# A change to a kernel

A Trainium2 kernel in raw Bass. Each change is traced through the code before it is run; then its result is given, and at the end why.

## The inputs

From the reference program:

~~~python
D_MODEL = 1024
BATCH = 1
SEQ = 256
DEPTH = 2
CHUNK = 64
N_MIXERS = 2
HEAD_SIZE = 64
N_HEADS = D_MODEL // HEAD_SIZE
D_FF = 4 * D_MODEL
CONV_WIDTH = 3
D_DECAY_LORA = 64
D_AAA_LORA = 64
D_MV_LORA = 32
D_GATE_LORA = 160
N_CONV_LAYERS = (DEPTH + 1) // 2
N_RWKV_LAYERS = DEPTH // 2
N_VRES = max(N_RWKV_LAYERS - 1, 0)
N_MOD = 6
NORM_EPS = 1e-6
GN_EPS = 64e-5
Q_BLOCK = 128
HEAD_DIM = 64
A_HEADS = D_MODEL // HEAD_DIM
A_KV_HEADS = 4
IDX_HEADS = 8
IDX_DIM = 64
TOPK_MAX = 256
B_HEADS = D_MODEL // HEAD_DIM
D_FF_2 = 4 * D_MODEL
ROPE_THETA = 10000.0
EPS = 1e-6
N_A = DEPTH // 2
N_B = DEPTH - N_A
A_Q = A_HEADS * HEAD_DIM
A_KV = A_KV_HEADS * HEAD_DIM
A_QI = IDX_HEADS * IDX_DIM
A_IN = A_Q + 2 * A_KV + A_QI + IDX_DIM + IDX_HEADS
A_SPLITS = [A_Q, A_Q + A_KV, A_Q + 2 * A_KV, A_Q + 2 * A_KV + A_QI, A_Q + 2 * A_KV + A_QI + IDX_DIM]
B_QK = B_HEADS * HEAD_DIM
B_KV_IN = 2 * B_QK + B_HEADS
_drawn_inputs = setup_inputs
def setup_inputs(seed=0):
    out = dict(first_inputs(seed))
    for name, value in second_inputs(seed + 1).items():
        if name != "x":
            out[name + "_2"] = value
    return out
def setup_inputs(seed=0):
    import zlib
    import numpy as np
    out = dict(_drawn_inputs(seed))
    spreads = {}
    factors = {'rw_w1': 6.603,
     'rw_w2': 5.769,
     'rw_a0': 2.797,
     'rw_a1': 3.127,
     'rw_a2': 2.884,
     'rw_ln_w': 2.964,
     'rw_ln_b': 4.306,
     'g_kv_2': 29.45,
     'g_attn_b_2': 28.976,
     'g_mlp_2': 4.816,
     'g_final_2': 30.468}
    for name, (base, spread) in spreads.items():
        noise = np.random.default_rng([zlib.crc32(name.encode()), seed]).standard_normal(out[name].shape)
        drawn = base * np.exp(spread * noise) if base else spread * noise
        out[name] = __import__('jax').numpy.asarray(drawn.astype(out[name].dtype))
    for name, factor in factors.items():
        out[name] = (out[name] * factor).astype(out[name].dtype)
    return out
~~~

## The kernel

This version passes the check below. Parts that the changes do not touch are left out, as marked.

~~~python
from contextlib import ExitStack
import concourse.bass as bass
import numpy as np
from concourse import mybir
ALU = mybir.AluOpType
ACT = mybir.ActivationFunctionType
F32 = mybir.dt.float32
F32R = mybir.dt.float32r
AX_X = mybir.AxisListType.X
P = 128
SEQ = 256
D = 1024
KT = D // P
QT = SEQ // P
FF = 4 * D
GROUPS = FF // D
HD = 64
HEADS = D // HD
# ... lines 19 to 27 left out
RD, RA, RG = 64, 64, 160
# ... lines 29 to 42 left out
CONST_COLS, CONST_AT = {}, [0]
# ... lines 44 to 50 left out
def constant_table():
    t = np.zeros((P, N_CONST), np.float32)
    def put(name, a):
        lo, hi = CONST_COLS[name]
# ... lines 55 to 84 left out
def build(nc, A, out):
    with ExitStack() as ctx:
        sems = {}
        def sem(name):
            if name not in sems:
                sems[name] = ctx.enter_context(nc.semaphore(name))
            return sems[name]
# ... lines 92 to 97 left out
        def at(name, shape, off, dt=F32):
            return nc.alloc_sbuf_tensor_at(name, shape, dt, offset=off)
        def new(name, shape, dt=F32):
            return at(name, shape, here(4 * int(np.prod(shape[1:]))), dt)
        FM = [P, KT, SEQ]
# ... lines 103 to 109 left out
        x = new("x", [P, QT, D])
# ... lines 111 to 115 left out
        tmp = new("tmp", FM)
        sq_off = top[0]
        sq = new("sq", FM)
        r_off = [here(FMB) for _ in range(6)]
        scr_off = here(26 * 1024)
# ... lines 121 to 123 left out
        const = [at(f"const{i}", [P, n], o) for i, (n, o) in enumerate(zip(part_cols, const_off))]
# ... lines 125 to 134 left out
        def c_(name):
            lo, hi = CONST_COLS[name]
            i = max(i for i in range(3) if CONST_AT[i] <= lo)
            return const[i][:, lo - CONST_AT[i]:hi - CONST_AT[i]]
        ident, mean_w, ones_w, head_ones, head_mean, rot_w = (c_(n) for n in ("ident", "mean", "ones", "head_ones", "head_mean", "rot"))
# ... lines 140 to 144 left out
        QUERY = (slice(0, P), slice(P, PACK))
        HALF = D // 2
        xs_sq, xs_rw = at("xs_sq", [P, QT, D], sq_off), at("xs_rw", [P, QT, D], r_off[2])
        junk_start, junk_later = at("junk_start", [P, 2, HALF], scr_off), at("junk_later", [P, 2, HALF], act_off[1])
# ... lines 149 to 151 left out
        gate_rows = [at(f"gate_row{i}", [P, D], o) for i, o in enumerate((sq_off + 4096, scr_off + 20 * 1024, sq_off + 4096, r_off[0]))]
        final_row, out_row = at("final_row", [P, D], r_off[0] + 4096), at("out_row", [P, D], r_off[0])
        vec_in = at("vec_in", [P, 3, P], scr_off + 8192)
        ada_off = act_off + [tmp_off] + r_off[0:5]
        ada_buf = [at(f"ada_buf{i}", [P, 2, D], o) for i, o in enumerate(ada_off)]
# ... lines 157 to 159 left out
        b_gate = at("b_gate", FM, scr_off + 16 * 1024)
        PADT = SEQ + 2
        u_pad = at("u_pad", [P, KT, PADT], scr_off)
        conv_y = at("conv_y", [P, 2, SEQ], scr_off + 8320)
        zf = [at(f"zf{i}", [P, 2, SEQ], scr_off + 12 * 1024 + 2048 * i) for i in range(2)]
        relu_b = [at(f"relu{i}", [P, 2, SEQ], scr_off + 16 * 1024 + 2048 * i) for i in range(2)]
        up_sum = [at(f"up_sum{i}", [P, 2, SEQ], scr_off + 16 * 1024 + 2048 * i) for i in range(2)]
        RW = [at(f"rw{i}", FM, r_off[i]) for i in range(6)]
        rw_r, rw_k, rw_v, rw_c, rw_a, rw_kk = RW
        lora1 = at("lora1", [P, KT, RD + RA + RG], scr_off)
# ... lines 170 to 177 stand in the diff
        ka_mix, ss_inv = at("ka_mix", FM, act_off[2]), at("ss_inv", FM, act_off[3])
        neg_ka = small[:, 40:48]
        rms_fin, rms_both, rms_square = (small[:, 48 + 2 * i:50 + 2 * i] for i in range(3))
        ss_f = small[:, 54:58].rearrange("p (a n) -> p a n", a=QT)
        root_row, sin_root, cos_root = (rstd[:, i, :] for i in range(3))
# ... lines 183 to 190 left out
        def scratch_new(name, shape):
            off = scr_off + next_at[1]
# ... lines 193 to 206 left out
        y_wkv, g_wkv = tmp, sq
# ... lines 208 to 214 left out
        vB_tok = at("vB_tok", [P, QT, D], r_off[2])
# ... lines 216 to 223 left out
        f_z = at("f_z", [P, SEQ], scr_off + 10 * 1024)
        f_e = at("f_e", [P, SEQ], scr_off + 11 * 1024)
        f_l = at("f_l", [P, SEQ], scr_off + 16 * 1024)
        f_cum = at("f_cum", [P, SEQ], scr_off + 17 * 1024)
        f_neg = at("f_neg", [P, SEQ], scr_off + 18 * 1024)
        b_f = at("b_f", [P, 1], scr_off + 24 * 1024)
        cum_q = at("cum_q", [P, QT, HEADS], scr_off + 24 * 1024 + 64)
        pair_bias = [at(f"pair_bias{i}", [P, 2, PACK], scr_off + 18 * 1024 + 3072 * i) for i in range(2)]
        pair_logit = [at(f"pair_logit{i}", [P, 2, PACK], r_off[5] + 3072 * i) for i in range(2)]
        pair_probs = [at(f"pair_probs{i}", [P, 2, PACK], scr_off + 3072 * i) for i in range(2)]
        pair_turned = at("pair_turned", [P, 2, 3, P], scr_off + 8192)
        pair_stat = [at(f"pair_stat{i}", [P, 3, QT, 2], scr_off + 11264 + 64 * i) for i in range(2)]
        out_tok = at("out_tok", [P, QT, D], scr_off)
        assert top[0] <= nc.sbuf_usable_end, (top[0], nc.sbuf_usable_end)
        acc = [ctx.enter_context(nc.psum_tensor(f"acc{i}", [P, 2, SEQ], F32)) for i in range(4)]
        un_pair = ctx.enter_context(nc.psum_tensor("un", [P, 2, 2, SEQ], F32))
        side_pair = ctx.enter_context(nc.psum_tensor("side", [P, 2, 2, SEQ], F32))
# ... lines 241 to 246 stand in the diff
                    3: (('bonus', 1),), 4: (('var', 2),), 6: (('bonus', 2),), 7: (('bonus', 3),)}
        GROUP_ACT = {0: (('square', 0),), 1: (('square', 1), ('root', 0)), 3: (('root', 1), ('square', 2)),
                     4: (('shift', 0),), 5: (('shift', 1), ('root', 2)), 7: (('shift', 2),), 9: (('shift', 3),)}
        GROUP_DVE = {0: (('center', 0), ('center', 1)), 1: (('bonus', 0),), 2: (('center', 2),), 3: (('bonus', 1),),
# ... lines 251 to 258 left out
        def cols(w, c0, n=UC, r0=0):
            return [(0, n, w[r0:r0 + D, c0:c0 + n].rearrange("(t p) n -> p t n", p=P))]
# ... lines 261 to 276 left out
        def add_mlp(w1, w2):
            first = len(units)
            for g in range(GROUPS):
                for j in range(UPD):
                    add(cols(w1, g * D + j * UC))
                add_wide(w2, g * D)
            return first
        w_in_a, w_kv = A["w_in_a_2"][0], A["w_kv_b_2"]
        U_CONV_IN = add_dense(A["conv_w_in"][0], 3 * D)
        U_CONV_OUT = add_wide(A["conv_w_out"][0])
        U_MLP = [add_mlp(A["mlp_w1"][0], A["mlp_w2"][0])]
        U_RWK = add_dense(A["rw_w_rkv"][0, 1], D)
        U_RWR = add_dense(A["rw_w_rkv"][0, 0], D)
        U_RWV = add_dense(A["rw_w_rkv"][0, 2], D)
        U_RWO = add_wide(A["rw_w_o"][0])
        U_MLP.append(add_mlp(A["mlp_w1"][1], A["mlp_w2"][1]))
        A_K, A_V, A_QI, A_KI = D, D + 256, D + 512, D + 1024
# ... lines 294 to 302 left out
        U_OA = add_wide(A["w_o_a_2"][0], 0, BY_ROWS)
        U_MLP.append(add_mlp(A["w_up_2"][0], A["w_down_2"][0]))
        U_F = add([(0, HEADS, cols(w_kv, 2 * D, HEADS)[0][2]), (HEADS, 32, cols(w_kv, 0, 32 - HEADS)[0][2])])
# ... lines 306 to 316 left out
        W_HALF = (slice(0, KT // 2), slice(KT // 2, KT))
# ... lines 318 to 342 left out
        const_in, const_b_in, x_loaded, vec_loaded, lora_loaded, bf_loaded = (sem(n) for n in ("const_in", "const_b_in", "x_loaded", "vec_loaded", "lora_loaded", "bf_loaded"))
# ... lines 344 to 399 left out
        for n, step in enumerate(wkv_prepare):
# ... lines 401 to 413 left out
        HEAD = (slice(0, HD), slice(HD, P))
        def pair_banks(p):
            return (acc[0], acc[1]) if p < PAIRS_BESIDE else (un[0], un[1])
        four_banks = (acc[3], acc[2], acc[3], un[0])
# ... lines 418 to 427 left out
        def _(sp):
            sp.dma_start(vec_in[:, 0:2, :], A["vec_table"][0:2 * P].rearrange("(t r) q -> r t q", r=P)).then_inc(vec_loaded, 16)
            sp.dma_start(vec_in[0:N_VEC - 2 * P, 2, :], A["vec_table"][2 * P:]).then_inc(vec_loaded, 16)
            sp.dma_start(const[0][:], A["const_table"][:, CONST_AT[0]:CONST_AT[1]]).then_inc(const_in, 16)
            sp.dma_start(x[:], A["x"][0].rearrange("(a p) d -> p a d", p=P)).then_inc(x_loaded, 16)
            def load_unit(u):
                if u >= NSTAGE:
                    sp.wait_ge(lo_made, 2 * (u - NSTAGE + 1))
                for lo, hi, src in units[u]:
                    sp.dma_start(stage_wide[u % NSTAGE] if u in wide else stage[u % NSTAGE][:, :, lo:hi], src).then_inc(landed[u % NSTAGE], 32 // len(units[u]))
            def load_piece(k):
                if k >= ADA_ONCE + ADA_RING:
                    sp.wait_ge(ada_used, k - ADA_RING + 1)
                sp.dma_start(ada_buf[ada_slot(k)][:], ada_src(k)).then_inc(ada_landed[ada_slot(k) - ADA_ONCE], 16)
            def row_of(vec):
                return A["vec_table"][vec:vec + KT].rearrange("t q -> (t q)").unsqueeze(0).to_broadcast([P, D])
            for k in range(ADA_FIRST):
                if k == ADA_FIRST - 1:
                    load_unit(0)
                sp.dma_start(ada_buf[ada_slot(k)][:], ada_src(k)).then_inc(ada_first_landed[k], 16)
            for u in range(1, NU):
                if u == U_MLP[0] + 8:
                    sp.dma_start(const[1][:], A["const_table"][:, CONST_AT[1]:CONST_AT[2]]).then_inc(sem("const_mid_in"), 16)
                    sp.wait_ge(sem("x_ready"), x_done(N_MLP0))
                    for (lo, hi, _), name in zip(LORA_COLS, ("rw_w1", "rw_a1", "rw_g1")):
                        sp.dma_start(lora1[:, :, lo:hi], A[name][0].rearrange("(t p) n -> p t n", p=P)).then_inc(sem("lora1_loaded"), 16)
                if u == U_RWK + NSTAGE:
                    sp.wait_ge(sem("x_ready"), x_done(N_RW))
# ... lines 456 to 462 stand in the diff
                    sp.dma_start(final_row[:], row_of(VEC_FINAL)).then_inc(sem("final_row_in"), 16)
                if u == U_MLP[3] + UPD:
                    sp.wait_ge(sem("x_ready"), x_done(N_MLP3))
                    sp.dma_start(out_row[:], row_of(VEC_GFIN)).then_inc(sem("out_row_in"), 16)
                if u == U_F:
                    sp.wait_ge(sem("x_ready"), x_done(N_MLP2))
                    sp.dma_start(b_f[:], A["b_f_2"].unsqueeze(0).to_broadcast([P // HEADS, HEADS])).then_inc(bf_loaded, 16)
# ... lines 470 to 473 left out
                elif u > NSTAGE and u + 8 < N_ADA:
                    load_piece(u + 8)
            out_v = out[0].rearrange("(a p) d -> p a d", p=P)
            for k, (a, n) in enumerate(pieces(N_CONV)):
                sp.wait_ge(sem("out_made"), k + 1)
                sp.dma_start(x_piece(out_v, a, n), x_piece(out_tok, a, n)).then_inc(sem("stored"), 16)
            sp.wait_ge(sem("stored"), 16 * 4)
        tp_done, x_ready = sem("tp_done"), sem("x_ready")
        sq_ready, ss_summed, log_done, root_ready, rms_ready = (sem(n) for n in ("sq_ready", "ss_summed", "log_done", "root_ready", "rms_ready"))
        xs_low_made, xs_high_made, turned, first_done = (sem(n) for n in ("xs_low_made", "xs_high_made", "turned", "first_done"))
        row_done, row_out, out_made, final_made = (sem(n) for n in ("row_done", "row_out", "out_made", "final_made"))
        scaled_made, sq_f_ready, both_ready, square_ready, root_row_done, root_row_out, tables_made = (
# ... lines 486 to 492 stand in the diff
        g_done, gk_done, tok_done, tok_out, inv_ready, lak_ready, end_ready = (
            sem(n) for n in ("g_done", "gk_done", "tok_done", "tok_out", "inv_ready", "lak_ready", "end_ready"))
        xn_read, nm_ready, t1_done, t1_out, dx_done = (sem(n) for n in ("xn_read", "nm_ready", "t1_done", "t1_out", "dx_done"))
        rhs_done, rhs_out, u_done, u_out, y_done, y_out, s_done, state_ready = (
# ... lines 497 to 509 left out
        def _(pool):
# ... lines 511 to 519 left out
            for lo, hi, which in LORA_COLS:
                mu = vecT[:, VEC_MU + 8 * which:VEC_MU + 8 * which + 8].unsqueeze(2).to_broadcast([P, KT, hi - lo])
                G.tensor_tensor(lora1_mu[:, :, lo:hi], lora1[:, :, lo:hi], mu, ALU.mult).then_inc(lora1_scaled, 1)
# ... lines 523 to 529 left out
            def build_bk(s):
                pool.wait_ge(sem("exp_ready"), 2 * s + 2)
                pool.wait_ge(tok_done, 2 * s)
                t = slice(2 * s, 2 * s + 2)
# ... lines 534 to 537 left out
            def build_ar(s):
                if s >= 2:
                    pool.wait_ge(y_done, CHUNKS * (s - 1))
                t = slice(2 * s, 2 * s + 2)
# ... lines 542 to 546 left out
            def gate_products(s):
                t = slice(2 * s, 2 * s + 2)
                spread = lambda vec: vecT[:, vec + 2 * s:vec + 2 * s + 2].unsqueeze(2).to_broadcast([P, 2, SEQ])
                link(G.tensor_tensor(rw_c[:, t, :], rw_r[:, t, :], rw_k[:, t, :], ALU.mult))
                G.tensor_tensor(rw_c[:, t, :], rw_c[:, t, :], spread(VEC_RK), ALU.mult).then_inc(rk_ready, 1)
                if s == 0:
                    pool.wait_ge(lora2_out, 20)
# ... lines 554 to 557 left out
            for s in range(SLOTS):
                for j in WKV_LEVELS[1:]:
                    for q in range(2):
# ... lines 561 to 564 left out
                        G.tensor_tensor(n_m[(j - 1) % 2][:, q, :, :], nb_t[s % 2][:, q, :, 0:CHUNK],
                                        level_t[:, j, :].unsqueeze(1).to_broadcast([P, CHUNKS, CHUNK]), ALU.mult).then_inc(nm_ready, 1)
# ... lines 567 to 607 left out
        def _(act):
            A_ = nc.scalar.activation
            def split_half(u, s):
# ... lines 611 to 617 left out
                half = W_HALF[s]
                if u == U_F:
                    A_(four_of(w_hi[u % 2], half), four_times(stage[u % NSTAGE], half), ACT.Copy).then_inc(hi_made, 1)
                    return
                A_(w_hi[u % 2][:, half, 0:n], stage[u % NSTAGE][:, half, 0:n], ACT.Copy).then_inc(hi_made, 1)
# ... lines 623 to 645 left out
            def norm_root(n, a):
                act.wait_ge(ss_summed, QT * n + a + 1)
                A_(ss_log[:, a:a + 1], ss_all[:, a:a + 1], ACT.Ln, bias=eps_norm, scale=1.0 / D).then_inc(log_done, 1)
                act.wait_ge(log_done, QT * n + a + 1)
                A_(root[:, a:a + 1], ss_log[:, a:a + 1], ACT.Exp, scale=-0.5).then_inc(root_ready, 1)
            def scale_high(n, a):
                if n in TURNED:
                    act.wait_ge(rms_ready, QT * n + a + 1)
                    A_(x_piece(xs_of(n), a, 1), x_piece(x, a, 1), ACT.Copy, scale=rms[:, a:a + 1]).then_inc(xs_high_made, 1)
# ... lines 655 to 679 left out
            def both_roots(n):
                act.wait_ge(ss_summed, QT * n + QT)
                A_(ss_log, ss_all, ACT.Ln, bias=eps_norm, scale=1.0 / D).then_inc(log_done, QT)
                act.wait_ge(log_done, QT * n + QT)
                A_(root, ss_log, ACT.Exp, scale=-0.5).then_inc(root_ready, QT)
            def tiles_high(n, tiles, dst, gain_):
                for t in tiles:
# ... lines 687 to 691 left out
                    A_(dst[:, t, :], raw_tile(t), ACT.Copy, scale=gain_[:, t:t + 1]).then_inc(h_hi_made, 1)
# ... lines 693 to 717 left out
            def norm_split(n, gain_, shift, later=None):
                base = H_BASE[n]
                for t in range(KT):
# ... lines 721 to 726 left out
                    A_(h_hi[:, t, :], tmp[:, t, :], ACT.Copy).then_inc(h_hi_made, 1)
                if later is not None:
                    split(later)
            def row_copy(r, low, high):
                act.wait_ge(row_done, r + 1)
                A_(gate_rows[r][:, 0:HALF], flat(low), ACT.Copy)
                A_(gate_rows[r][:, HALF:D], flat(high), ACT.Copy).then_inc(row_out, 1)
            def z_split(zc, j):
                act.wait_ge(zf_ready, zf_count(zc))
                A_(z_hi[:, 2 * j:2 * j + 2, :], zf[zc % 2][:], ACT.Copy).then_inc(z_hi_made, 1)
            def evac(u, v, dst, scale=1.0):
                act.wait_ge(unit_done, u + 1)
                A_(dst, un[v % 2][:], ACT.Copy, scale=scale).then_inc(un_free, 1)
            def mlp(m, n_next, gain_next=None):
                u, v, zc = U_MLP[m], V_MLP[m], Z_MLP[m]
                for g in range(GROUPS):
                    for j in range(UPD):
# ... lines 744 to 747 left out
                        else:
                            act.wait_ge(unit_done, uu + 1)
                            A_(up_sum[j % 2][:], up_pair[j % 2][:, :, 1, :], ACT.Copy).then_inc(low_copied, 1)
# ... lines 751 to 753 left out
                        else:
# ... lines 755 to 757 left out
                            if m == 0:
                                copy_set(ada_set_copied_at(S_MLP + 2 * UPD * g + j))
                                if g == GROUPS - 1:
                                    row_copy(1, stat_ps, misc)
                        if g == 0 and m >= 2:
# ... lines 763 to 766 left out
                            elif j == 2:
# ... lines 768 to 773 left out
                    elif n_next in DEFERRED:
# ... lines 775 to 777 left out
            def copy_set(s):
# ... lines 779 to 783 left out
                A_(ada_row[s % 2][:], ada_sums(s)[:, s % 2, :], ACT.Copy).then_inc(ada_copied, 1)
# ... lines 785 to 793 left out
            for j in range(12):
                if j < 8:
                    dst = (b_gate if j < 4 else tmp)[:, 2 * (j % 4):2 * (j % 4) + 2, :]
# ... lines 797 to 801 left out
                if j == 8:
                    row_copy(0, acc[0], acc[1])
# ... lines 804 to 808 left out
            def mix_split(m):
                act.wait_ge(mix_ready, m + 1)
                A_(mix_dst[m // KT][:, m % KT, :], mixf[:, m % 4, :], ACT.Copy).then_inc(mix_hi, 1)
# ... lines 812 to 814 left out
            for m in range(KT, 2 * KT):
                mix_split(m)
            def wkv_build(s):
                if s:
                    act.wait_ge(built, s)
# ... lines 820 to 834 stand in the diff
                    if n % 2 == 0:
                        act.wait_ge(lora2_done, 2 * half + n // 2 + 1)
                    A_(rw_a[:, t, :], acc[n // 2][:, n % 2, :], ACT.Sigmoid, bias=vecT[:, VEC_A0 + t:VEC_A0 + t + 1]).then_inc(lora2_out, 1)
                    A_(rw_c[:, t, :], acc[2 + n // 2][:, n % 2, :], ACT.Sigmoid, bias=vecT[:, VEC_W0 + t:VEC_W0 + t + 1]).then_inc(lora2_out, 1)
            for j in range(12):
                dst = (rw_k, rw_r, rw_v)[j // 4]
                evac(U_RWK + j, V_RKV + j, dst[:, 2 * (j % 4):2 * (j % 4) + 2, :])
                split(U_RWK + j + 2)
                if j == 3:
                    for m in range(2 * KT, 3 * KT):
# ... lines 845 to 854 stand in the diff
                        A_(tmp[:, 2 * k:2 * k + 2, :], rw_kk[:, 2 * k:2 * k + 2, :], ACT.Square).then_inc(kksq_ready, 1)
                if j == 7:
                    load_tables(6)
                    for k in range(4):
                        s2 = slice(2 * k, 2 * k + 2)
                        act.wait_ge(ss_ready, k + 1)
                        link(A_(sq[:, s2, :], tmp[:, s2, :], ACT.Ln))
                        link(A_(sq[:, s2, :], sq[:, s2, :], ACT.Exp, scale=-0.5))
                        A_(ss_inv[:, s2, :], sq[:, s2, :], ACT.Square).then_inc(ss_root, 1)
# ... lines 864 to 867 left out
                if j == 9:
                    act.wait_ge(cum_ready, 1)
                    act.wait_ge(lora2_done, 8)
                    A_(w_end[:], rw_c[:].rearrange("p t (c s) -> p t c s", c=CHUNKS)[:, :, :, CHUNK - 1], ACT.Exp, scale=-DECAY).then_inc(end_ready, 1)
                    wkv_build(0)
                if j == 10:
                    act.wait_ge(sem("rw_ready"), 1)
                    for k in range(4):
                        act.wait_ge(lora2_done, 4 + k + 1)
                        A_(g_wkv[:, 2 * k:2 * k + 2, :], acc[k][:], ACT.Copy).then_inc(lora2_out, 1)
            def group_step(step, j):
                if step == "square":
                    t = slice(*GN_GROUPS[j])
                    act.wait_ge(yc_ready, j + 1)
                    A_(rw_kk[:, t, :], y_wkv[:, t, :], ACT.Square).then_inc(ycsq_ready, 1)
                elif step == "root":
                    t = slice(*GN_GROUPS[j])
# ... lines 885 to 893 left out
            for slot in range(SLOTS + 1):
                for n, (step, s, j, q) in enumerate(wkv_steps(slot)):
                    if step == "gram":
                        act.wait_ge(g_done, 2 * s + q + 1)
                        act.wait_ge(xn_read, 2 * s + q + 1)
                        A_(v_tok[s % 2][:, q, :, :], half_bank(un[q], 1), ACT.Copy).then_inc(tok_out, 1)
                    elif step == "tok":
                        act.wait_ge(tok_done, 2 * s + q + 1)
                        A_(bk_tok[s % 2][:, q, :, :, :].rearrange("p b c s -> p (b c s)"), flat(un[q]), ACT.Copy).then_inc(tok_out, 1)
                        if q == 1 and s + 1 < SLOTS:
                            wkv_build(s + 1)
                    elif step == "t1":
                        act.wait_ge(t1_done, 10 * s + 2 * (j - 1) + q + 1)
                        A_(t1[:, q, :, :], half_bank(acc[q], 0), ACT.Copy).then_inc(t1_out, 1)
                    elif step == "rhs":
                        act.wait_ge(rhs_done, CHUNKS * s + j + 1)
                        A_(wkv_rhs[:], two_pairs(stat_ps), ACT.Copy).then_inc(rhs_out, 1)
                    elif step == "u":
                        act.wait_ge(u_done, CHUNKS * s + j + 1)
                        A_(wkv_u[:], two_pairs(stat_ps, P), ACT.Copy).then_inc(u_out, 1)
                    for group in GROUP_ACT.get(n, ()) if slot == SLOTS else ():
                        group_step(*group)
            def rw_split(j):
# ... lines 917 to 920 left out
                A_(z_hi[:, 2 * j:2 * j + 2, :], rw_k[:, 2 * j:2 * j + 2, :], ACT.Copy).then_inc(z_hi_made, 1)
# ... lines 922 to 956 left out
            def four_high(b, j):
                act.wait_ge(pv_done, b + 2 * j + 2)
                A_(z_hi[:, 2 * j:2 * j + 2, :], four_banks[j][:], ACT.Copy).then_inc(z_hi_made, 1)
            def rope_load(u, v, r, n, scale=1.0, signal=None):
# ... lines 961 to 963 left out
                A_(rope_in[r % 2][:, 0:n, :], un[v % 2][:, 0:n, :], ACT.Copy, scale=scale).then_inc(signal or un_free, 1)
# ... lines 965 to 971 left out
            def score_relus(qt):
                act.wait_ge(score_done, qt + 1)
                for n in range(IDX_HEADS // 2):
# ... lines 975 to 977 left out
                    A_(score_r[n % 2][:, :, 0:KEYS[qt]], acc[n][:, :, 0:KEYS[qt]], ACT.Relu).then_inc(score_relu, 1)
# ... lines 979 to 988 left out
            for j in range(KV_HEADS):
                src = kA_fm[HD * (j % 2):HD * (j % 2) + HD, j // 2, :]
                A_(k_dup[0:HD, j, :], src, ACT.Copy)
                A_(k_dup[HD:P, j, :], src, ACT.Copy).then_inc(kdup_ready, 1)
# ... lines 993 to 1019 left out
            A_(root_row, flat(acc[0])[:, 0:SEQ], ACT.Copy).then_inc(root_row_out, 1)
# ... lines 1021 to 1033 left out
            for m in range(1, B_BESIDE - 1):
                split(U_F + m + 2)
                if m in (3, 4):
                    for r in range(4):
                        act.wait_ge(f_bcast, m - 2)
                        A_(cum_k[:, 8 * (m - 3) + 2 * r:8 * (m - 3) + 2 * r + 2, :], acc[r][:], ACT.Copy).then_inc(cumk_ready, 1)
# ... lines 1040 to 1066 left out
        def _(dve):
# ... lines 1068 to 1074 left out
            def split_half(u, s):
# ... lines 1076 to 1079 left out
                half = W_HALF[s]
# ... lines 1081 to 1099 left out
            def scale_low(n, a):
                for lo, hi in ((0, HALF),) if a == 0 else ((0, HALF // 2), (HALF // 2, HALF)):
                    V.tensor_scalar(xs_of(n)[:, a, lo:hi], x[:, a, lo:hi], rms[:, a:a + 1], None, ALU.mult).then_inc(xs_low_made, 1)
# ... lines 1103 to 1124 left out
            def tiles_low(n, tiles, hi, lo, gain_):
                for t in tiles:
                    dve.wait_ge(h_hi_made, H_BASE[n] + h_lows(n, t, hi is z_hi))
                    V.scalar_tensor_tensor(out=lo[:, t, :], in0=raw_tile(t), scalar=gain_[:, t:t + 1], in1=hi[:, t, :].bitcast(F32),
                                           op0=ALU.mult, op1=ALU.subtract).then_inc(h_lo_made, 1)
            def norm_split(n, gain_, shift, later=None):
                base = H_BASE[n]
                def full(t):
                    dve.wait_ge(turned, KT * TURNED.index(n) + t + 1)
                    V.tensor_scalar(tmp[:, t, :], turned_tile(t), gain_[:, t:t + 1], shift[:, t:t + 1], ALU.mult, ALU.add).then_inc(full_made, 1)
                full(0)
                for t in range(KT):
# ... lines 1137 to 1139 left out
                    V.tensor_tensor(h_lo[:, t, :], tmp[:, t, :], h_hi[:, t, :].bitcast(F32), ALU.subtract).then_inc(h_lo_made, 1)
# ... lines 1141 to 1283 left out
            V.tensor_copy(c_rep[:], c_silu.unsqueeze(2).to_broadcast([P, KT, 32])).then_inc(rep_ready, 1)
# ... lines 1285 to 1307 left out
            for j in range(12):
                if j < 8:
                    split(U_CONV_IN + j + 2)
                else:
# ... lines 1312 to 1315 left out
                    V.tensor_tensor(u_pad[:, t0:t0 + 2, 2:PADT], un[(V_CONV + j) % 2][:], tmp[:, t0:t0 + 2, :], ALU.mult).then_inc(un_free, 1)
# ... lines 1317 to 1347 left out
            def mix_low(m):
                hi, lo = mix_dst[m // KT]
# ... lines 1350 to 1352 left out
                V.tensor_tensor(lo[:, m % KT, :], mixf[:, m % 4, :], hi[:, m % KT, :].bitcast(F32), ALU.subtract).then_inc(mix_lo, 1)
            for t in range(KT):
# ... lines 1355 to 1357 left out
                V.tensor_scalar(sq[:, t, 0:1], tmp[:, t, 0:1], -1.0, None, ALU.mult).then_inc(xx_ready, 1)
# ... lines 1359 to 1370 left out
            for j in range(12):
# ... lines 1372 to 1382 left out
                if j == 5:
                    dve.wait_ge(lora2_out, 16)
# ... lines 1385 to 1388 left out
                if j == 6:
                    for k in range(4):
                        dve.wait_ge(ss_done, k + 1)
                        V.tensor_scalar(tmp[:, 2 * k:2 * k + 2, :], acc[k][:], 1e-24, None, ALU.max).then_inc(ss_ready, 1)
                if j == 8:
                    dve.wait_ge(ss_ready, 4)
# ... lines 1395 to 1422 left out
            def keep_y(s, c):
                dve.wait_ge(y_done, CHUNKS * s + c + 1)
                V.tensor_copy(y_wkv[:, 2 * s:2 * s + 2, CHUNK * c:CHUNK * (c + 1)], two_pairs(misc, P)).then_inc(y_out, 1)
            for slot in range(SLOTS + 1):
                for n, (step, s, j, q) in enumerate(wkv_steps(slot)):
# ... lines 1428 to 1437 left out
                    elif step == "tok":
                        dve.wait_ge(gk_done, 2 * s + q + 1)
                        V.tensor_tensor(nk_t[s % 2][:, q, :, :], bank4(acc[2 + q]), bc4(c_("masks"), CHUNKS), ALU.mult).then_inc(lak_ready, 1)
                    elif step == "dx":
# ... lines 1442 to 1447 left out
                        V.tensor_tensor(x_, late(flat(acc[2 + q])[:, 2 * P:4 * P], j), x_, ALU.add).then_inc(inv_ready, 1)
# ... lines 1449 to 1554 left out
            V.tensor_tensor(cos_root, c_("cos"), flat(acc[0])[:, 0:SEQ], ALU.mult).then_inc(tables_made, 1)
# ... lines 1556 to 1643 left out
        def _(pe):
            MM = nc.tensor.matmul
# ... lines 1646 to 1732 left out
            def turn_raw(n, tiles):
                half = 2 if tiles[0] == 0 else 4
                if n == N_A:
                    pe.wait_ge(scaled_made, half)
                else:
                    pe.wait_ge(x_ready, x_done(n) - 4 + half)
# ... lines 1739 to 1795 left out
            def mlp(m, n):
                u, v, zc = U_MLP[m], V_MLP[m], Z_MLP[m]
                for g in range(GROUPS):
# ... lines 1799 to 1812 left out
                    if m == 0 and g == GROUPS - 1:
                        pe.wait_ge(ada_added, ADA_SETS)
                        row_of_columns(1, mods[0][:, 40:48], stat_ps, misc)
# ... lines 1816 to 1825 left out
            for i, n in enumerate((P, P, N_VEC - 2 * P)):
                ins = nc.tensor.transpose(flat0[:, P * i:P * i + n], vec_in[0:n, i, :], ident[0:n, 0:n])
# ... lines 1828 to 1833 left out
            for j in range(12):
# ... lines 1835 to 1837 left out
                if j == 8:
                    pe.wait_ge(ada_added, 3)
                    row_of_columns(0, mods[0][:, 16:24], acc[0], acc[1])
# ... lines 1841 to 1845 left out
            pe.wait_ge(row_out, 2)
            keep_warm(V_RKV, 3)
            turn_first(N_RW)
            def lora1_products(t):
                if t == 0:
# ... lines 1851 to 1870 stand in the diff
            def mix_done(m0):
                def ready(kt):
                    if m0 == 0:
                        lora1_products(kt)
                    pe.wait_ge(mix_lo, m0 + kt + 1)
                return ready
            for j in range(12):
# ... lines 1878 to 1885 stand in the diff
                    for k in range(4):
                        pe.wait_ge(kksq_ready, k + 1)
                        for m in range(2):
# ... lines 1889 to 1901 stand in the diff
                if step == "bonus":
                    pe.wait_ge(inv_ready, 12 * SLOTS)
                    if j >= 2:
                        pe.wait_ge(bonus_ready, j - 1)
                    pe.wait_ge(rk_ready, j + 1)
                    for m in range(2):
                        ins = MM(bonus_bank[j][:, m, :], head_ones, rw_c[:, 2 * j + m, :], start=True, stop=True)
# ... lines 1909 to 1912 left out
                elif j == 0:
                    pe.wait_ge(inv_ready, 12 * SLOTS)
                for m, t in enumerate(range(*GN_GROUPS[j])):
                    ins = MM(gn_bank[j][:, m, :], head_mean, (y_wkv if step == "mean" else rw_kk)[:, t, :], start=True, stop=True)
                ins.then_inc(gn_mean_done if step == "mean" else gn_var_done, 1)
            def by_head(out_, lhs, rhs, start=True, stop=True):
                for rows in HEAD:
                    ins = MM(out_[rows], lhs[rows], rhs[rows], start=start, stop=stop, skip_group_check=True)
                return ins
            def last_of_y(i, c):
                for m in range(2):
                    ins = by_head(two_pairs(misc, P)[:, m, :], wkv_u[:, m, :], nb_t[i][:, m, c, CHUNK:2 * CHUNK], start=False)
                ins.then_inc(y_done, 1)
            for slot in range(SLOTS + 1):
                for n, (step, s, j, q) in enumerate(wkv_steps(slot)):
# ... lines 1928 to 1930 left out
                    if step == "gram":
# ... lines 1932 to 1938 left out
                        for c in range(CHUNKS):
                            ins = by_head(bank4(acc[q])[:, c, :], b_fm[:, q, c, :], ar[i][:, q, c, :])
# ... lines 1941 to 1944 left out
                        for c in range(CHUNKS):
                            ins = by_head(bank4(acc[2 + q])[:, c, :], k_fm[:, q, c, :], ar[i][:, q, c, :])
                        ins.then_inc(gk_done, 1)
                    elif step == "tok":
# ... lines 1949 to 1954 left out
                    elif step == "t1":
# ... lines 1956 to 1958 left out
                        for c in range(CHUNKS):
                            ins = by_head(half_bank(acc[q], 0)[:, c, :], n_m[(j - 1) % 2][:, q, c, :], xn[:, c, :])
# ... lines 1961 to 2023 left out
            def rot(r, n, v):
# ... lines 2025 to 2027 left out
                MM(misc[:, 0:n, :], rot_w, rope_in[r % 2][:, 0:n, :], start=True, stop=True).then_inc(rot_done, 1)
# ... lines 2029 to 2076 left out
            def index_scores(qt):
# ... lines 2078 to 2081 left out
                for h in range(IDX_HEADS):
                    lo = HD * (h % 2)
# ... lines 2084 to 2092 left out
            def rot_query(j):
                v = V_A + 5 + j
                pe.wait_ge(un_free, freed(v))
                MM(un[v % 2][:], rot_w, rope_in[(ROPE_Q + j) % 2][:], start=True, stop=True).then_inc(rot_done, 1)
# ... lines 2097 to 2166 left out
            def forget_rows(n):
                for m in range(2):
                    for g in range(4):
                        rows, head = slice(32 * g, 32 * g + HEADS), 32 * g + 8 * n + 2 * g + m
# ... lines 2171 to 2242 left out
~~~

## The check

Each version is built for the chip and then run in the instruction-level simulator with its race detector on. The run must end, and the outputs must be finite and agree with the reference within bounds. A version can fail by a data race, a semaphore race, a deadlock, NaN or inf, wrong values, a read of memory that it has not written, or a refusal by the build. The simulator fills memory that was never written with NaN and refuses most reads of bytes that still belong to an earlier tile.

## Change 1, to the kernel above

~~~diff
--- before.py
+++ after.py
@@ -170,8 +170,9 @@
         lora_w2 = at("lora_w2", [P, D], scr_off + 9216)
         lora_a2 = lora_w2
         lora_g2a = at("lora_g2a", [P, D], scr_off + 14336)
-        lora_g2b = at("lora_g2b", [32, D], scr_off + 18432)
-        lora_h = at("lora_h", [P, 4, SEQ], scr_off + 22528)
+        lora_g2b = at("lora_g2b", [P, 2, P], scr_off + 18432)
+        lora_h = at("lora_h", [P, 3, SEQ], scr_off + 22528)
+        lora_tok = at("lora_tok", [P, QT, 3 * P], scr_off)
         lora1_mu = at("lora1_mu", [P, KT, RD + RA + RG], r_off[3])
         LORA_COLS = ((0, RD, 1), (RD, RD + RA, 4), (RD + RA, RD + RA + RG, 5))
         mixf = at("mixf", [P, 4, SEQ], r_off[5])
@@ -241,6 +242,7 @@
         un = [un_pair[:, i, :, :] for i in range(2)]
         stat_ps, misc = side_pair[:, 0, :, :], side_pair[:, 1, :, :]
         up_pair = (un_pair, side_pair)
+        side_row = side_pair[:, :, :, :].rearrange("p i a s -> p i (a s)")
         GN_GROUPS = ((0, 2), (2, 4), (4, 6), (6, 8))
         gn_bank, bonus_bank = acc, (un[0], un[1], un[0], un[1])
         GROUP_PE = {0: (('mean', 0), ('mean', 1)), 1: (('bonus', 0), ('var', 0)), 2: (('var', 1), ('mean', 2)),
@@ -456,7 +458,9 @@
                     sp.dma_start(lora_w2[0:RD, :], A["rw_w2"][0]).then_inc(lora_loaded, 16)
                     sp.dma_start(lora_w2[RD:RD + RA, :], A["rw_a2"][0]).then_inc(lora_loaded, 16)
                     sp.dma_start(lora_g2a[:, :], A["rw_g2"][0, 0:P, :]).then_inc(lora_loaded, 16)
-                    sp.dma_start(lora_g2b[:, :], A["rw_g2"][0, P:RG, :]).then_inc(lora_loaded, 16)
+                    last_g2 = A["rw_g2"][0, P:RG, :].rearrange("r (i g c) -> g r i c", g=4, c=P)
+                    for g in range(4):
+                        sp.dma_start(lora_g2b[32 * g:32 * g + 32, :, :], last_g2[g]).then_inc(lora_loaded, 16)
                 if u == U_MLP[1] + UPD:
                     sp.wait_ge(sem("x_ready"), x_done(N_MLP1))
                     sp.dma_start(const[2][:], A["const_table"][:, CONST_AT[2]:]).then_inc(const_b_in, 16)
@@ -486,7 +490,8 @@
             sem(n) for n in ("scaled_made", "sq_f_ready", "both_ready", "square_ready", "root_row_done", "root_row_out", "tables_made"))
         full_made, h_hi_made, h_lo_made = (sem(n) for n in ("full_made", "h_hi_made", "h_lo_made"))
         zf_ready, z_hi_made, z_lo_made, relu_ready = (sem(n) for n in ("zf_ready", "z_hi_made", "z_lo_made", "relu_ready"))
-        lora1_scaled, lora1_done, lora1_out, lora2_done, lora2_out = (sem(n) for n in ("lora1_scaled", "lora1_done", "lora1_out", "lora2_done", "lora2_out"))
+        lora1_scaled, lora1_done, lora1_out, lora1_turned, lora2_done, lora2_out = (
+            sem(n) for n in ("lora1_scaled", "lora1_done", "lora1_out", "lora1_turned", "lora2_done", "lora2_out"))
         xx_ready, mix_ready, mix_hi, mix_lo = (sem(n) for n in ("xx_ready", "mix_ready", "mix_hi", "mix_lo"))
         ka_mixed, kk0_ready, kksq_ready, ss_done, ss_ready, ss_root = (sem(n) for n in ("ka_mixed", "kk0_ready", "kksq_ready", "ss_done", "ss_ready", "ss_root"))
         cum_ready, exp_ready, built = (sem(n) for n in ("cum_ready", "exp_ready", "built"))
@@ -820,15 +825,17 @@
                 t = slice(2 * s, 2 * s + 2)
                 A_(w_cum[:], rw_c[:, t, :], ACT.Exp, scale=-DECAY).then_inc(exp_ready, 1)
                 A_(w_inv[:], rw_c[:, t, :], ACT.Exp, scale=DECAY).then_inc(exp_ready, 1)
-            def lora1_outs(n):
+            def lora1_outs():
                 act.wait_ge(lora1_done, 1)
-                if n == 0:
-                    A_(lora_h[0:RD, 0, :], stat_ps[0:RD, 0, :], ACT.Tanh).then_inc(lora1_out, 1)
-                elif n == 1:
-                    A_(lora_h[RD:RD + RA, 1, :], stat_ps[RD:RD + RA, 0, :], ACT.Copy).then_inc(lora1_out, 1)
-                else:
-                    A_(lora_h[:, 2, :], stat_ps[:, 1, :], ACT.Sigmoid).then_inc(lora1_out, 1)
-                    A_(lora_h[0:RG - P, 3, :], misc[0:RG - P, 0, :], ACT.Sigmoid).then_inc(lora1_out, 1)
+                A_(lora_tok[:, :, 0:RD], side_row[:, :, 0:RD], ACT.Tanh).then_inc(lora1_out, 1)
+                A_(lora_tok[:, :, RD:P], side_row[:, :, RD:P], ACT.Copy).then_inc(lora1_out, 1)
+                A_(lora_tok[:, :, P:2 * P], side_row[:, :, P:2 * P], ACT.Sigmoid).then_inc(lora1_out, 1)
+                A_(lora_tok[:, :, 2 * P:3 * P].rearrange("p a (g c) -> p a g c", g=4),
+                   side_row[:, :, 2 * P:P + RG].unsqueeze(2).to_broadcast([P, QT, 4, RG - P]), ACT.Sigmoid).then_inc(lora1_out, 1)
+            def lora1_turned_out():
+                act.wait_ge(lora1_turned, 1)
+                A_(lora_h[:, 0:2, :], stat_ps[:, :, :], ACT.Copy).then_inc(lora1_out, 1)
+                A_(lora_h[:, 2, :], misc[:, 0, :], ACT.Copy).then_inc(lora1_out, 1)
             def lora2_outs(half):
                 for n in range(4):
                     t = 4 * half + n
@@ -845,10 +852,11 @@
                         mix_split(m)
                 if j == 0:
                     load_tables(2)
-                    for n in range(3):
-                        lora1_outs(n)
-                if 1 <= j <= 2:
-                    lora2_outs(j - 1)
+                    lora1_outs()
+                if j == 1:
+                    lora1_turned_out()
+                if 2 <= j <= 3:
+                    lora2_outs(j - 2)
                 if j == 5:
                     for k in range(4):
                         act.wait_ge(kk0_ready, k + 1)
@@ -1851,20 +1859,27 @@
                     pe.wait_ge(lora1_scaled, 3)
                 pe.wait_ge(xx_ready, t + 1)
                 turn_next(N_RW, t)
-                for n, (out_, lo, hi) in enumerate(((stat_ps[:, 0, :], 0, P), (stat_ps[:, 1, :], P, 2 * P), (misc[0:RG - P, 0, :], 2 * P, RD + RA + RG))):
-                    MM(out_, lora1[:, t, lo:hi], tmp[:, t, :], start=(t == 0 and n != 1), stop=False, skip_group_check=True)
-                    ins = MM(out_, lora1_mu[:, t, lo:hi], sq[:, t, :], start=False, stop=(t == KT - 1), skip_group_check=True)
+                for a in range(QT):
+                    q = slice(P * a, P * a + P)
+                    MM(side_row[:, a, 0:P + RG], tmp[:, t, q], lora1[:, t, :], start=(t == 0), stop=False, skip_group_check=True)
+                    ins = MM(side_row[:, a, 0:P + RG], sq[:, t, q], lora1_mu[:, t, :], start=False, stop=(t == KT - 1), skip_group_check=True)
                 if t == KT - 1:
                     ins.then_inc(lora1_done, 1)
+            def lora1_turns():
+                pe.wait_ge(lora1_out, 4)
+                for n, to in enumerate((stat_ps[:, 0, :], stat_ps[:, 1, :], misc[:, 0, :])):
+                    for a in range(QT):
+                        ins = nc.tensor.transpose(to[:, P * a:P * a + P], lora_tok[:, a, P * n:P * n + P], ident)
+                ins.then_inc(lora1_turned, 1)
             def lora2_products(half):
                 if half == 0:
-                    pe.wait_ge(lora_loaded, 16 * 4)
-                    pe.wait_ge(lora1_out, 4)
+                    pe.wait_ge(lora_loaded, 16 * 7)
+                    pe.wait_ge(lora1_out, 6)
                 else:
                     pe.wait_ge(lora2_out, 8)
                 for n in range(4):
                     t = 4 * half + n
-                    MM(acc[n // 2][:, n % 2, :], lora_a2[RD:RD + RA, P * t:P * t + P], lora_h[RD:RD + RA, 1, :], start=True, stop=True)
+                    MM(acc[n // 2][:, n % 2, :], lora_a2[RD:RD + RA, P * t:P * t + P], lora_h[RD:RD + RA, 0, :], start=True, stop=True)
                     ins = MM(acc[2 + n // 2][:, n % 2, :], lora_w2[0:RD, P * t:P * t + P], lora_h[0:RD, 0, :], start=True, stop=True)
                     if n % 2:
                         ins.then_inc(lora2_done, 1)
@@ -1878,8 +1893,10 @@
                 free_bank(V_RKV + j)
                 unit(U_RWK + j, un[(V_RKV + j) % 2], ((h_hi, h_lo), (z_hi, z_lo), (h_hi, h_lo))[j // 4],
                      mix_done(KT * (j // 4)) if j % 4 == 0 else None)
-                if 1 <= j <= 2:
-                    lora2_products(j - 1)
+                if j == 1:
+                    lora1_turns()
+                if 2 <= j <= 3:
+                    lora2_products(j - 2)
                 if j == 6:
                     pe.wait_ge(lora2_out, 16)
                     pe.wait_ge(const_mid_in, 16)
@@ -1889,13 +1906,17 @@
                             ins = MM(acc[k][:, m, :], head_ones, tmp[:, 2 * k + m, :], start=True, stop=True)
                         ins.then_inc(ss_done, 1)
                 if j == 9:
-                    for t in range(KT):
-                        if t % 2 == 0:
-                            pe.wait_ge(ss_ready, t // 2 + 1)
-                        MM(acc[t // 2][:, t % 2, :], lora_g2a[:, P * t:P * t + P], lora_h[:, 2, :], start=True, stop=False)
-                        ins = MM(acc[t // 2][:, t % 2, :], lora_g2b[:, P * t:P * t + P], lora_h[0:RG - P, 3, :], start=False, stop=True)
-                        if t % 2:
-                            ins.then_inc(lora2_done, 1)
+                    for half in range(2):
+                        four = range(4 * half, 4 * half + 4)
+                        for t in four:
+                            if t % 2 == 0:
+                                pe.wait_ge(ss_ready, t // 2 + 1)
+                            MM(acc[t // 2][:, t % 2, :], lora_g2a[:, P * t:P * t + P], lora_h[:, 1, :], start=(t % 2 == 0), stop=False, skip_group_check=True)
+                        for t in four:
+                            rows = slice(32 * (t % 4), 32 * (t % 4) + 32)
+                            ins = MM(acc[t // 2][:, t % 2, :], lora_g2b[rows, half, :], lora_h[rows, 2, :], start=False, stop=True, skip_group_check=True)
+                            if t % 2:
+                                ins.then_inc(lora2_done, 1)
             pe.wait_ge(lora2_out, 20)
             pe.wait_ge(un_free, freed(V_RKV + 11))
             def group_step(step, j):
~~~

### Trace

1. The hunks in order.
 - SBUF layout: `lora_g2b` becomes `[P, 2, P]` at +18432, `lora_h` becomes `[P, 3, SEQ]` at +22528, and `lora_tok` `[P, 2, 384]` is new at `scr_off`.
 - `side_row` views the banks `stat_ps` and `misc` as `[P, 2, 512]`.
 - The last `rw_g2` load becomes four DMAs on `lora_loaded`.
 - A semaphore `lora1_turned` is added.
 - ACT: `lora1_outs` writes `lora_tok`, and `lora1_turned_out` writes `lora_h`. The calls move to j = 0, 1 and 2..3.
 - PE: the first LoRA product gives tokens on partitions; six transposes are added; `lora2_products` moves to j = 2..3 with new counts; the gate product at j = 9 is split into four row groups.

2. Layout bytes. `lora_tok` is 2*384*4 = 3072 bytes, +0 to +3072. `lora1` is 8*288*4 = 9216 bytes, +0 to +9216, so they overlap. `lora_w2` starts at 9216, `lora_g2a` ends at 18432, `lora_g2b` now ends at 19456 and `lora_h` at 25600. The region of 26 KiB still holds everything, and `top` does not move.

3. Can `lora_tok` overwrite `lora1` while it is read? ACT starts with `act.wait_ge(lora1_done, 1)`, which the last matmul of t = 7 increments. Matmuls complete in program order, as the Trainium skill's TensorE page states. Pool's reads of `lora1` for `lora1_mu` come before `lora1_scaled`, which PE waits on at 3 before the products. Both kinds of reader are finished, so this closes.

4. Who next writes +0 to +3072? PE reads `lora_tok` until `lora1_turned`, at j = 1. The scratch allocations of the WKV phase are left out. The printed writers there follow `exp_ready`, made at ACT j = 9, after `lora2_done` 8. DVE's j = 5 work waits for `lora2_out` 16, which also follows the transposes. No printed line writes there earlier.

5. The DMAs. "r (i g c) -> g r i c" with g = 4, c = 128 gives i = 2 and column 512i + 128g + c, which is tile t = 4i + g. Thus `lora_g2b[32g + r, i, c]` holds row 128 + r of tile 4i + g. The reader uses `rows` from t % 4 and index `half`; t = 6 gives g = 2, i = 1, column 768. It matches. The loads count w2, a2, g2a and four pieces: 7, and PE waits for `16 * 7`, the full total, so no partial sum can satisfy it.
 Partitions 32 to 127 of +18432 are newly written. Their earlier users printed are `b_gate` and `relu1`, full-partition buffers at the same columns as the old load's, and the block starts with a wait on `x_done(N_RW)`, after the phases that used them.

6. First product. Out `side_row[:, a, 0:288]` is 1152 bytes in one bank per a. The stationary operand `tmp[:, t, q]` is 128 by 128 and the moving one `lora1[:, t, :]` 128 by 288. At t = 0 `start` is True once per bank; the `sq` product and t = 1..7 accumulate. Only one group lives in each bank. Result: token row, columns w 0:64, a 64:128, g 128:288. Earlier readers of the two banks are covered by `pe.wait_ge(row_out, 2)`.

7. ACT outputs. The Tanh, Copy and Sigmoid pieces write columns 0:64, 64:128 and 128:256. The last reads `[P, 2, 32]` broadcast to `[P, 2, 4, 32]` and writes 256:384 as four copies of 32. That is four dimensions with partitions first, which an operand can carry. All 384 columns of both a are written, so no transpose reads unwritten bytes. Four increments meet `pe.wait_ge(lora1_out, 4)`.

8. Transposes. Output `to[:, P*a:P*a+P]` is features by tokens, fp32 in and out. n = 0, 1 go to the halves of `stat_ps`, n = 2 to `misc[:, 0, :]`. ACT's reads of these banks are finished by the wait on 4. Several transposes in one bank clear bits but keep data, and nothing accumulates. ACT waits `lora1_turned` 1, copies both banks, and `lora1_out` reaches 6. `lora_h[:, 0]` has w on 0:64 and a on 64:128; index 1 has g's first 128; index 2 has the last 32 four times. The changed `lora_a2` operand uses `lora_h[RD:RD + RA, 0, :]`, so partitions agree.

9. Deadlock from the moved calls? PE j = 1 waits for ACT j = 0's outputs, which need only unit 0 and `lora1_done`. PE j = 2 waits for 6 from ACT j = 1, which needs unit 1 and the transposes. PE j = 3 waits for `lora2_out` 8 from ACT j = 2. ACT j = 3 has the `mix_split` loop before `lora2_outs(1)`; it needs mixes 16 to 23. DVE's printed wait for 16 stands at j = 5. Pool's mix lines are left out, and no printed wait there asks for `lora2_out` 16 first. ACT's splits at j = 0..3 precede the added waits, so units 2 to 5 have weights. No cycle appears.

10. Tables and later counts. `load_tables(2)` stays before Tanh and Sigmoid, and `load_tables(6)` is at j = 7, after the moved Sigmoids. `lora2_out` is still 16 after half 1 and 20 after the gates. `lora2_done` gets 2 + 2 + 4 = 8.

11. Gate product, t = 0, 1 in `acc[0]`. The t = 0 matmul has `start` True and clears the bank; t = 1 has `start` False and finds clear bits, so it overwrites columns 256:512. The `lora_g2b` products then add to both. t = 2..3 do the same in `acc[1]`, and half 1 in `acc[2]` and `acc[3]`. Each start follows `ss_ready`, DVE's read of that bank. The sum is right, and each increment follows both products of its bank.

12. Row groups: the t = 0 product uses rows 0:32 and t = 1 rows 32:64, both into `acc[0]`, adjacent in issue. The PSUM page warns that TensorE writes from different row tiles into one bank and quadrant may collide. Both write all 128 partitions, so this hazard is real on the chip; `by_head` avoids it through separate output quadrants. Does the check see it? Both are on one queue, and the TensorE page gives in-order start and end for matmuls, so an ordering detector sees them as ordered. Whether the simulator models row-tile overlap is not shown; this stays open as the main risk. Start partition 96 with 32 rows is a legal row tile.

13. Weighing. Layout, counts, accumulation bits and values all close. The riskiest new memory reuse is `lora_tok` over `lora1`, closed by `act.wait_ge(lora1_done, 1)`. The remaining fault is the possible row-tile bank conflict at j = 9, which would be reported as B if modelled. The forecast is a pass, with that reservation.

Verdict before the run: it passes the check (chance of passing: 66 in 100).

### Result

The version failed with a data race.

~~~text
PsumBankConflict: PSUM bank conflict (core 0): PE WRITE(acc0) and the earlier PE WRITE(acc0) both use PSUM bank 0, partitions 0-31, and nothing orders them: the earlier instruction is PE instruction #2852 and engine PE is only synchronized with PE instructions through #2751. PSUM collision: two Tensor Engine matmuls from different row tiles (stationary operands at SBUF partitions 0 and 32, tiling mode 32x128) write the same PSUM bank quadrant (partitions 0-127 and 0-127) without ordering. The PE array runs different row tiles of one tiling mode concurrently; on trn2 this is NRT error 1004 (PSUM_COLLISION) at 4 or more fp32 columns per matmul and silently wrong sums at 1-2 columns.
Prior Instruction I-8899 :  PE Matmult out=[dt.float32@acc0_set:[[512, 128], [1, 256]]] in=[dt.float32@lora_h_120_set+512:[[768, 32], [1, 256]], dt.float32@lora_g2b_119_set:[[256, 32], [1, 128]]] start_tensor_calc=False stop_tensor_calc=True tile_size=(32, 128) tile_position=(0, 0) 
Current Instruction I-8900 :  PE Matmult out=[dt.float32@acc0_set+256:[[512, 128], [1, 256]]] in=[dt.float32@lora_h_120_set+25088:[[768, 32], [1, 256]], dt.float32@lora_g2b_119_set+8192:[[256, 32], [1, 128]]] start_tensor_calc=False stop_tensor_calc=True tile_size=(32, 128) tile_position=(32, 0)  update:S[lora2_done]++1
~~~

## Trying a fix

Step 12 found this fault. The message's matmuls, I-8899 and I-8900, are t = 0 and t = 1: positions (0, 0) and (32, 0), both in `acc0`. The other halves of the banks repeat it. A repair must keep each bank on one row group: `t // 2`.

~~~diff
--- before.py
+++ after.py
@@ -459,5 +459,5 @@
                     sp.dma_start(lora_w2[RD:RD + RA, :], A["rw_a2"][0]).then_inc(lora_loaded, 16)
                     sp.dma_start(lora_g2a[:, :], A["rw_g2"][0, 0:P, :]).then_inc(lora_loaded, 16)
-                    last_g2 = A["rw_g2"][0, P:RG, :].rearrange("r (i g c) -> g r i c", g=4, c=P)
+                    last_g2 = A["rw_g2"][0, P:RG, :].rearrange("r (g i c) -> g r i c", g=4, c=P)
                     for g in range(4):
                         sp.dma_start(lora_g2b[32 * g:32 * g + 32, :, :], last_g2[g]).then_inc(lora_loaded, 16)
@@ -1908,5 +1908,5 @@
                 if j == 9:
                     for half in range(2):
-                        four = range(4 * half, 4 * half + 4)
+                        four = range(half, KT, 2)
                         for t in four:
                             if t % 2 == 0:
@@ -1914,5 +1914,5 @@
                             MM(acc[t // 2][:, t % 2, :], lora_g2a[:, P * t:P * t + P], lora_h[:, 1, :], start=(t % 2 == 0), stop=False, skip_group_check=True)
                         for t in four:
-                            rows = slice(32 * (t % 4), 32 * (t % 4) + 32)
+                            rows = slice(32 * (t // 2), 32 * (t // 2) + 32)
                             ins = MM(acc[t // 2][:, t % 2, :], lora_g2b[rows, half, :], lora_h[rows, 2, :], start=False, stop=True, skip_group_check=True)
                             if t % 2:
~~~

Tiles 0, 2, 4, 6 and then 1, 3, 5, 7 go to four banks, and bank k always uses rows 32k. The DMA puts tile 2g + i at group g, index i, as the reader expects. Even tiles clear each bank before odd tiles overwrite its other half. All four `lora2_done` increments now come from odd tiles, in bank order, so the count stays 8. A hidden later fault, such as wrong values from the new token layout, is the main risk, and a modest one. Chance of passing: 88 in 100.

The patched version passed the check.

The run confirms that one row group per bank passes the check; the patched version was not run on a chip. It cures the fault: no wait is added, and four row groups still go to four banks. The first `lora2_done` of j = 9 now follows all four `ss_ready` waits. That does not delay ACT's read of `acc[0]` into `g_wkv`: ACT already has `act.wait_ge(lora2_done, 8)` at j = 9 in both versions. "A repair must keep each bank on one row group" is too strict, since an ordering between the two matmuls of a bank beyond PE queue order would also remove the fault. "The other halves of the banks repeat it" is wrong: t = 2, 3 in `acc[1]`, 4, 5 in `acc[2]` and 6, 7 in `acc[3]` do.

## Why change 1 failed

The Trainium skill's PSUM page gives the rule: TensorE writes from different row tiles of one tiling mode may not meet in one bank and quadrant. Software must order them, and neither disjoint columns nor queue order is enough. Before the change every `lora_g2b` product used rows 0 to 31, hence one row tile.

A chip would be harmed: the same page measures error 1004 at four or more fp32 columns per matmul, and these write `SEQ`.

The trace in hindsight. Step 12 went wrong. It found the pair and called the hazard "real on the chip", then discounted it for the check: "an ordering detector sees them as ordered". In-order start and end of matmuls was taken as ordering, though the same PSUM page says that row tiles need software synchronization. No wait stands between the t = 0 and t = 1 calls in the printed loop, which, with that rule, was reason enough to forecast a data race.

Step 12's remark that "`by_head` avoids it through separate output quadrants" holds for its `out_[rows]`. Step 11 verified the accumulation bits correctly, but they do not bear on concurrent access. Step 13 ranked the hazard as a reservation on a pass, although nothing in the printed code orders the pair. Step 5's column arithmetic is right for the failing layout; the patched version changes the layout and the reader together.

To carry over. When matmuls are placed on row tiles of the array, list the row tile and the output bank and quadrant of each, and compare every two that only the PE queue orders, whether or not they are neighbours; two different row tiles of one tiling mode may write one bank and quadrant only with an ordering beyond PE queue order.
